# A change to a kernel

A Trainium2 kernel in raw Bass. Each change is traced through the code before it is run; then its result is given, and at the end why.

## The inputs

From the reference program:

~~~python
D_MODEL = 1024
BATCH = 1
SEQ = 512
DEPTH = 1
MIX_WIDTH = D_MODEL
POOL_WIDTH = D_MODEL // 4
POOL_WINDOWS = (2, 4, 8, 16)
POOL_GROUP = POOL_WIDTH // len(POOL_WINDOWS)
HEAD_DIM = 64
ATTN_WIDTH = MIX_WIDTH - POOL_WIDTH
N_HEADS = ATTN_WIDTH // HEAD_DIM
DILATED_CONFIGS = ((128, 1), (512, 4), (2048, 16))
BLOCK = 128
ROPE_THETA = 10000.0
IN_WIDTH = POOL_WIDTH + 3 * ATTN_WIDTH
_FF_RAW = -(-8 * D_MODEL // 3)
D_FF = ((_FF_RAW + 255) // 256) * 256
EPS = 1e-6
DEPTH_2 = 2
CHUNK = 64
N_MIXERS = 2
RET_HEADS = 4
RET_QK_DIM = 256
RET_V_DIM = 512
RET_IN = 2 * RET_HEADS * RET_QK_DIM + 2 * RET_HEADS * RET_V_DIM
SB_HEADS = 16
SB_HEAD_DIM = D_MODEL // SB_HEADS
SB_QBLOCK = 128
FFN_HIDDEN = -(-(8 * D_MODEL) // (3 * 256)) * 256
N_RET = (DEPTH_2 + 1) // 2
N_SB = DEPTH_2 // 2
_drawn_inputs = setup_inputs
def setup_inputs(seed=0):
    out = dict(first_inputs(seed))
    for name, value in second_inputs(seed + 1).items():
        if name != "x":
            out[name + "_2"] = value
    return out
def setup_inputs(seed=0):
    import zlib
    import numpy as np
    out = dict(_drawn_inputs(seed))
    spreads = {}
    factors = {'mix_norm_2': 3.348,
     'ffn_norm_2': 4.622,
     'ret_out_norm_2': 7.667,
     'sb_q_norm_2': 99.496,
     'sb_k_norm_2': 99.315}
    for name, (base, spread) in spreads.items():
        noise = np.random.default_rng([zlib.crc32(name.encode()), seed]).standard_normal(out[name].shape)
        drawn = base * np.exp(spread * noise) if base else spread * noise
        out[name] = __import__('jax').numpy.asarray(drawn.astype(out[name].dtype))
    for name, factor in factors.items():
        out[name] = (out[name] * factor).astype(out[name].dtype)
    return out
~~~

## The kernel

This version passes the check below. Parts that the changes do not touch are left out, as marked.

~~~python
from contextlib import ExitStack
import numpy as np
import concourse.bass as bass
from concourse import mybir
P = 128
T = 512
D = 1024
DC = D // P
FF = 2816
FC = FF // P
HALF = FC // 2
SEVEN = (7, 8, 8)
# ... lines 13 to 19 left out
RET_H, RET_QT, RET_VT = 4, 2, 4
PAIRS3 = 8
TB = T // P
# ... lines 23 to 27 left out
LOG_EXP = "natural_log_exp_and_others"
# ... lines 29 to 47 left out
G_RET = G_POOL + POOL_TILES
G_Q = G_RET + RET_H * RET_VT
G_K = G_Q + 1
G_EPS = G_K + 1
G_COLS = G_EPS + 1
WIDE = 1280
T_AT = [0, 512, 1024, 896]
S_AT = [896, 1024, 512, 0]
def t_width(block):
    return T - P * block
def s_width(block):
    return P * (block + 1)
class Unit:
    def __init__(self, first, i=0, step=0):
# ... lines 62 to 64 left out
        self.first = first
# ... lines 66 to 74 left out
        self.eng, self.sem, self.base, self.n, self.start = eng, sem, 0, 0, 0
    def at(self, index, per, but=0):
        self.n = 0
        self.base = index * per + (self.start - but)
    def end(self, count=None):
# ... lines 80 to 86 left out
def build(nc, ins, out_t):
    ctx = ExitStack()
    with ctx:
        def alloc(stack, name, shape, dt=F32):
            return stack.enter_context(nc.sbuf_tensor(name, shape, dt))
        def sb(name, shape, dt=F32):
            return alloc(ctx, name, shape, dt)
        def sem(name):
            return ctx.enter_context(nc.semaphore(name))
        def scratch(tensors):
            with ExitStack() as stack:
                return [alloc(stack, *t) for t in tensors]
        X = sb("X", [P, DC, T])
        HH = sb("HH", [P, DC, T], F32R)
        HL = sb("HL", [P, DC, T], F32R)
# ... lines 102 to 104 left out
        RB = sb("RB", [P, T])
        ACC = sb("ACC", [P, T])
        SQ = scratch([(f"SQ{s}", [P, T]) for s in range(2)])
        ACCH, ACCL = scratch([("ACCH", [P, T], F32R), ("ACCL", [P, T], F32R)])
        sb("SQ_SPACE", [P, 2 * T])
        GAINS = sb("GAINS", [P, G_COLS])
        RBT = sb("RBT", [P, TB])
        IDENT = sb("IDENT", [P, P])
# ... lines 113 to 115 left out
        MH, _, ML, G1, SG, U1, _, F = scratch([
            ("MH", [P, FC, T], F32R), ("PAST_MH", [P, 128]), ("ML", [P, FC, T], F32R), ("G1", [P, T]), ("SG", [P, T]),
            ("U1", [P, T]), ("HD_SPACE", [P, T]), ("F", [P, DC, T])])
        TH, _, SH7, SL7, _, HD, _, S3, TL, R = scratch([
# ... lines 120 to 122 left out
        TB22, _, SUMS7, _, _, _, TSUM = scratch([
            ("TB22", [P, 4, T // 2]), ("UP_TO_SL7", [P, 6 * T + 16 + 28 * P]), ("SUMS7", [P, 28, P]), ("UP_TO_HD", [P, 112]),
            ("HD_TILES", [P, FC * T]), ("G1_TO_S3", [P, 4 * T]), ("TSUM", [P, 16, T // 2])])
        _, RAW3, WH3, _, WL3 = scratch([("TILES_H", [P, FC - 4, T]), ("RAW3", [P, DC, P]), ("WH3", [P, DC, P], F32R),
                                        ("TILES_L", [P, (FC - 2) * T + 128]), ("WL3", [P, DC, P], F32R)])
        _, RAW7 = scratch([("TILES_M1H", [P, DC * T]), ("RAW7", [P, DC, P])])
        _, RAW5 = scratch([("UP_TO_PR", [P, 26 * T]), ("RAW5", [P, DC, P])])
        _, RAW6 = scratch([("ALL_TILES", [P, 2 * FC * T + 128]), ("RAW6", [P, HALF, P])])
# ... lines 131 to 154 left out
        M2H, M2L, CS2, SN2, DECAY, QT2, KT2, SC2, _, O2, SG2, TA, TC, SH = scratch([
# ... lines 156 to 159 left out
        _, QL, KL, SL, VL = scratch([
            ("UP_TO_QT2", [P, 35 * T]), ("QL", [P, RET_QT, T], F32R), ("KL", [P, RET_QT, T], F32R),
            ("SL", [P, WIDE], F32R), ("VL", [P, TB, T], F32R)])
        _, VH, _, QH, KH = scratch([
# ... lines 164 to 184 stand in the diff
        SUMS = {1: 1, 3: 2, 5: 3, 6: 4, 7: 5}
        MEANS = {0: 1, 2: 2, 4: 3, 5: 4, 6: 5, 7: 6}
# ... lines 187 to 190 left out
        B = [ctx.enter_context(nc.psum_tensor(f"B{n}", [P, T], F32)) for n in range(8)]
# ... lines 192 to 255 left out
        s_act = sem("scalar_steps")
        def gain(base, c):
            return GAINS[:, bass.ds(c + base, 1)]
        def wait_unit(eng, u):
            eng.wait_ge(s_unit, u.index + 1)
        def split_hi(act, u, chunks):
            if not chunks:
                return
            raw, wh, _ = place(u, chunks)
            act.wait_ge(s_raw[u.s], u.m * 16 + 16)
            if isinstance(u.m, int) and u.index in OWN:
                act.wait_ge(s_unit, OWN_FREE[u.index])
            elif not (isinstance(u.m, int) and u.index < 2):
                act.wait_ge(s_hi_used, u.index + 1 - back(u))
            if isinstance(u.m, int) and u.index == 4:
                act.wait_ge(s_lo, 3)
            act.copy(wh, raw).then_inc(s_hi, 1)
        def use_unit(pe, u, bank, chunks, xh, xl, k0=0, start=True, stop=True, before=None):
# ... lines 274 to 279 left out
        def high_part(pe, u, bank, chunks, xh, xl, k0=0, start=True, halfway=None, at=DC // 2):
            wh = WH[u.s]
            pe.wait_ge(s_hi, u.index + 1)
# ... lines 283 to 288 stand in the diff
        def low_part(pe, u, bank, chunks, xh, k0=0, stop=True):
            wl = WL[u.s]
# ... lines 291 to 295 left out
        def start_unit(pe, u, bank, chunks, xh, xl, before, k0=0, start=True):
# ... lines 297 to 307 left out
        def some_chunks(pe, u, bank, which, xh, xl, before, weights=None):
# ... lines 309 to 317 left out
        def finish_unit(pe, u, bank, chunks, xh, xl, before, k0=0, stop=True, weights=None):
# ... lines 319 to 381 left out
        r_sum_lo = sem("r_sum_lo")
        r_mean = sem("r_mean_ready")
# ... lines 384 to 391 stand in the diff
        b_sqh = sem("b_squares_hi")
        b_sql = sem("b_squares_lo")
        b_mean = sem("b_qk_mean")
        b_rq = sem("b_qk_rnorm")
        b_qk = sem("b_qk_ready")
        b_vs = sem("b_v_scaled")
# ... lines 398 to 424 stand in the diff
                if isinstance(u.m, int) and (u.index in OWN or u.index in BACK):
                    sp.wait_ge(s_raw[u.s], u.m * 16)
                if not (isinstance(u.m, int) and (u.index < 2 or u.index in OWN)):
                    sp.wait_ge(s_lo, u.index + 1 - back(u))
                sp.dma_start(place(u, chunks)[0], source).then_inc(s_raw[u.s], 16)
            at = {False: 0, True: 0}
            first = 0
            for count, chunks, large in STRETCHES:
                stream = ins["w_large" if large else "w_small"].rearrange("u p (c n) -> u p c n", c=chunks)
                start = 0
                if first == 0:
                    sp.dma_start(GAINS[:], ins["gains"]).then_inc(s_gains, 16)
# ... lines 437 to 465 left out
                if first == U_RET:
                    for n in range(2):
                        load_unit(Unit(first + n), stream[at[large] + n], chunks)
                    start = 1
                if first == U_SB:
# ... lines 471 to 477 stand in the diff
                    start = (U_LAST - U_SB) // 2 + 1
                if start < count // 2:
                    with sp.Fori(start, count // 2) as i:
# ... lines 481 to 484 left out
            for c in range(DC - 1):
                sp.wait_ge(s_taken, 8 * 5 + c + 1)
                sp.dma_start(out_t[:, c, :], X[:, c, :]).then_inc(s_out, 16)
            sp.wait_ge(s_taken, 8 * 5 + DC)
            sp.dma_start(out_t[:, DC - 1, SECOND], X[:, DC - 1, SECOND]).then_inc(s_out, 16)
            sp.wait_ge(s_out, 16 * DC + 16)
        @block.gpsimd
        def _(pool):
# ... lines 493 to 508 left out
            for count, chunks in stretches:
# ... lines 510 to 530 left out
                if first == U_SB + 2:
                    pool.wait_ge(b_sql, 1)
                    split_lo(Unit(U_SB + 2), chunks)
                    pool.wait_ge(b_qk, 2)
                    split_lo(Unit(U_SB + 3), chunks)
                    start = 1
# ... lines 537 to 543 stand in the diff
                if start < count // 2:
# ... lines 545 to 549 left out
        def _(pe):
            def mean_of_sum(n):
                if n == 0:
                    pe.wait_ge(s_sq_used, DC)
                    pe.matmul(B[7][:], MEAN[:], ACC[:], start=True, stop=True).then_inc(s_mean, 1)
# ... lines 555 to 561 left out
            def last_by_halves(n, t, units, chunks, xh, xl, banks, means):
                outs = [(B[b][:, 0:T // 2], half) for b, half in zip(banks, (FIRST, SECOND))]
                mean_first, mean_second = (B[b][:, 0:T // 2] for b in means)
                for u in units[:-1]:
                    _, wh, wl = place(u, chunks)
# ... lines 567 to 578 left out
                _, wh, wl = place(u, chunks)
# ... lines 580 to 778 left out
            def some_out(b, which):
                if 0 in which:
                    if b == 0:
                        pe.wait_ge(a_vs, PAIRS1)
                    else:
                        pe.wait_ge(a_v, PAIRS1)
                some_chunks(pe, Unit(U_OUT1 + b), B[b][:], which, M1H, M1L, ready_m1)
# ... lines 786 to 914 left out
            def head_mean(h):
                if isinstance(h, int):
                    pe.wait_ge(r_acc, h * 3 + 3)
                    pe.matmul(B[7][:], MEAN[:], ACC[:], start=True, stop=True).then_inc(r_mean, 1)
                    return
                pe.wait_ge(r_sum_lo, h + 1)
                pe.matmul(B[7][:], MEANR[:], ACCH[:], start=True, stop=False)
                pe.matmul(B[7][:], MEANR[:], ACCL[:], start=False, stop=True).then_inc(r_mean, 1)
# ... lines 923 to 1069 left out
            def some_out(b, which):
                if 0 in which:
                    if b == 0:
                        pe.wait_ge(b_v, PAIRS3)
                    else:
                        pe.wait_ge(b_rq, PAIRS3 * 2)
                some_chunks(pe, Unit(U_OUT3 + b), B[b][:], which, M3H, M3L, ready_m3)
# ... lines 1077 to 1083 stand in the diff
                    pe.matmul(B[5][:], WH4[:, c, :], M3L[:, c, :], start=False, stop=False)
            def third_lo(which):
                pe.wait_ge(s_lo, U_LAST + 1)
                for c in which:
                    pe.matmul(B[5][:], WL4[:, c, :], M3H[:, c, :], start=False, stop=False)
            def finish_out(b):
                finish_unit(pe, Unit(U_OUT3 + b), B[b][:], DC, M3H, M3L, ready_m3)
            def stick_stage(j, jp, a, ap):
                u = None if j is None else Unit(U_SB + 3 * jp, j[1], 6)
                jj = None if j is None else j[0]
                first = isinstance(jj, int) and jj == 0
# ... lines 1095 to 1145 stand in the diff
                        pe.wait_ge(b_rq, jj * 2 + 1)
                    for sb_ in range(TB):
# ... lines 1148 to 1154 stand in the diff
                    pe.wait_ge(b_vs, jj + 1)
                    for tb in range(TB):
                        mm = pe.transpose(B[0][:, P * tb:P * tb + P], V3[:, P * tb:P * tb + P], IDENT[:])
                    mm.then_inc(b_vt, 1)
# ... lines 1159 to 1184 stand in the diff
                    finish_unit(pe, Unit(U_LAST), B[5][:], DC, M3H, M3L, ready_m3, weights=(WH4, WL4))
                else:
                    if first:
                        pe.wait_ge(s_taken, 8 * 4 - 1)
                        use_unit(pe, u, B[0][:], DC, HH, HL, before=ready_h(4))
                        mean_of_sum(6)
                    else:
# ... lines 1192 to 1212 stand in the diff
                        turn_v()
                        z(Z_ORDER[4:])
# ... lines 1215 to 1226 left out
        def _(act):
            EPSC = GAINS[:, G_EPS:G_EPS + 1]
# ... lines 1229 to 1242 left out
            def input_block(f):
                g_ffn = (G_FFN1, G_FFN2, G_FFN3)[f]
                for c in range(4):
                    act.activation(TB22[:, c, :], X[:, 4 + c, SECOND], ACT.Copy,
                                   scale=gain(g_ffn, 4 + c)).then_inc(t_b22, 1)
# ... lines 1248 to 1514 left out
                def copy_v():
                    act.wait_ge(a_vt, a + 1)
                    act.copy(VN1[:, ap, :, :], B[1][:].rearrange("p (t d) -> p t d", t=TB)).then_inc(a_v, 1)
# ... lines 1518 to 1578 left out
            def ret_head(h):
# ... lines 1580 to 1582 left out
                def copy_v(tb):
                    act.activation(VH[:, tb, :], B[tb][:], ACT.Copy, scale=RBT[:, tb:tb + 1]).then_inc(r_v, 1)
# ... lines 1585 to 1637 left out
            sum_hi(5)
# ... lines 1639 to 1697 stand in the diff
                        act.wait_ge(b_sql, jj * 2 + n)
                    act.activation(SQ3[:], QS[:, n, :], ACT.Square).then_inc(b_sq, 1)
                    act.wait_ge(b_sq, jj * 2 + n + 1)
                    if not (first and n == 0):
                        act.wait_ge(b_mean, jj * 2 + n)
                    act.copy(SQH[:], SQ3[:]).then_inc(b_sqh, 1)
                def mixed_hi(a):
# ... lines 1705 to 1767 stand in the diff
                stick_stage((i * 2 + 2, i + 1), 0, i * 2 + 1, 1)
                stick_stage((i * 2 + 3, i + 1), 1, i * 2 + 2, 0)
            last_hi()
            stick_stage(None, None, PAIRS3 - 1, 1)
# ... lines 1772 to 1779 left out
        def _(dve):
# ... lines 1781 to 1866 left out
                def weights(u):
                    dve.wait_ge(s_hi, u.index + 1)
                    dve.wait_ge(s_unit, u.index - 1)
                    raw, wh, wl = place(u)
                    dve.tensor_tensor(wl, raw, wh.bitcast(F32), ALU.subtract).then_inc(s_lo, 1)
# ... lines 1872 to 2182 left out
                def scale_v():
                    wait_unit(dve, u + 2)
                    if j:
                        dve.wait_ge(a_vt, j)
                    dve.tensor_tensor(V1[:], B[0][:], RB[:], ALU.mult).then_inc(a_vs, 1)
                def mixed_lo(a):
                    dve.wait_ge(s_m_hi, PAIR_DONE[a])
                    dst = a + POOL_TILES
                    dve.tensor_tensor(M1L[:, dst, :], B[7][:], M1H[:, dst, :].bitcast(F32),
                                      ALU.subtract).then_inc(s_m, 1)
# ... lines 2193 to 2293 left out
            def ret_head(h):
# ... lines 2295 to 2326 left out
                def scale(n, bank, dst, done):
# ... lines 2328 to 2378 left out
            rnorm(6)
            def stick_stage(j, jp, a, ap):
# ... lines 2381 to 2434 stand in the diff
                def scale_qk(n):
                    wait_unit(dve, u + n)
                    if not first:
                        dve.wait_ge(b_qk, jj * 2 + n - 1)
                    dve.tensor_tensor(QS[:, n, :], B[n][:], RB[:], ALU.mult).then_inc(b_qs, 1)
                def squares_lo(n):
                    dve.wait_ge(b_sqh, jj * 2 + n + 1)
                    if not (first and n == 0):
                        dve.wait_ge(b_mean, jj * 2 + n)
                    dve.tensor_tensor(SQL[:], SQ3[:], SQH[:].bitcast(F32), ALU.subtract).then_inc(b_sql, 1)
                def norm_qk(n):
                    dve.wait_ge(b_rq, jj * 2 + n + 1)
                    dve.wait_ge(b_qs, jj * 2 + n + 1)
# ... lines 2448 to 2511 stand in the diff
                stick_stage((i * 2 + 3, i + 1), 1, i * 2 + 2, 0)
            stick_stage(None, None, PAIRS3 - 1, 1)
# ... lines 2514 to 2518 left out
def tables():
# ... lines 2520 to 2531 left out
        branches += (dist >= 0) & (dist % dilation == 0)
    out["bias"] = np.where(branches > 0, 8.0 * np.log(np.maximum(branches, 1)), -1e30)
# ... lines 2534 to 2542 stand in the diff
    return {k: np.ascontiguousarray(v, np.float32) for k, v in out.items()}
def unit_tiles(w):
    k, n = w.shape
    return w.reshape(k // P, P, n // P, P).transpose(2, 1, 0, 3)
def halves(tiles):
    n, _, k, _ = tiles.shape
    return tiles.reshape(n, P, 2, k // 2, P).transpose(0, 2, 1, 3, 4).reshape(2 * n, P, k // 2, P)
def interleaved(*parts):
    return np.stack(parts, axis=1).reshape(-1, *parts[0].shape[1:])
# ... lines 2552 to 2595 left out
def kernel(**inputs):
# ... lines 2597 to 2601 left out
    ins = {k.removeprefix("in_"): nc.dram_tensor(k, a.shape, mybir.dt.from_np(a.dtype), kind="ExternalInput").ap()
# ... lines 2603 to 2608 left out
~~~

## The check

Each version is built for the chip and then run in the instruction-level simulator with its race detector on. The run must end, and the outputs must be finite and agree with the reference within bounds. A version can fail by a data race, a semaphore race, a deadlock, NaN or inf, wrong values, a read of memory that it has not written, or a refusal by the build. The simulator fills memory that was never written with NaN and refuses most reads of bytes that still belong to an earlier tile.

## Change 1, to the kernel above

~~~diff
--- before.py
+++ after.py
@@ -164,21 +164,15 @@
             ("HEADS_0_TO_2_H", [P, 12 * T]), ("VH", [P, TB, T], F32R), ("HEADS_0_TO_2_L", [P, 12 * T]),
             ("QH", [P, RET_QT, T], F32R), ("KH", [P, RET_QT, T], F32R)])
         SQ4, = scratch([("SQ4", [P, DC, T])])
-        XH_AT = 2 * T + 2 * TB * P + 2 * T + 2 * T + T + 5 * 2 * WIDE + 3 * P
-        (M3H, M3L, QT3, KT3, VN3, QS, SQH, SQL, RQ, ZS, LG, SP, SPH, SPL, LATER, ALL, HEADMEAN, XH, XL) = scratch([
+        (M3H, M3L, QT3, KT3, VN3, QS, SQH, SQL, RQ, STAY, BETA, ONES, PT3, HEADMEAN, HEADMEAN32, RAW4, WH4, WL4, LEFT) = scratch([
             ("M3H", [P, DC, T], F32R), ("M3L", [P, DC, T], F32R), ("QT3", [P, 2, T]), ("KT3", [P, 2, T]),
             ("VN3", [P, 2, TB, P]), ("QS", [P, 2, T]), ("SQH", [P, T], F32R), ("SQL", [P, T], F32R),
-            ("RQ", [P, T]), ("ZS", [P, 2, WIDE]),
-            ("LG", [P, 2, WIDE]), ("SP", [P, 2, WIDE]), ("SPH", [P, 2, WIDE], F32R), ("SPL", [P, 2, WIDE], F32R),
-            ("LATER", [P, P], F32R), ("ALL", [P, P], F32R),
-            ("HEADMEAN", [P, P], F32R), ("XH", [P, 2, 640], F32R), ("XL", [P, 2, 640], F32R)])
-        _, WL4, _, RAW4, _, WH4, _ = scratch([
-            ("TILES_3", [P, 2 * DC, T]), ("WL4", [P, DC, P], F32R), ("UP_TO_XH", [P, XH_AT]),
-            ("RAW4", [P, DC, P]), ("PAST_RAW4", [P, 2 * P]), ("WH4", [P, DC, P], F32R), ("PAST_WH4", [P, 2 * P])])
+            ("RQ", [P, 2, T]), ("STAY", [P, 2, WIDE]), ("BETA", [P, 2, WIDE]), ("ONES", [P, WIDE]), ("PT3", [P, 2, WIDE]),
+            ("HEADMEAN", [P, P], F32R), ("HEADMEAN32", [P, P]), ("RAW4", [P, DC, P]), ("WH4", [P, DC, P], F32R),
+            ("WL4", [P, DC, P], F32R), ("LEFT", [P, 2, WIDE + 8])])
         U_LAST = U_OUT3 + 2
-        MASK, V3, SQ3 = ACC, SQ[0], SQ[1]
+        MASK, V3, SQ3 = ACC[:, 0:2 * P], SQ[0], SQ[1]
         GS, US, CW = ACC, SQ[0], SQ[1][:, 0:T // 2]
-        TRI32, HEADMEAN32 = ZS[:, 0, 0:2 * P], ZS[:, 0, 2 * P:3 * P]
         CONSTS = [(IDENT[:], "ident"), (MEAN[:], "mean"), (BIAS[:], "bias"), (CS1[:], "cos1"), (SN1[:], "sin1"),
                   (INV[:], "inv_counts"), (WPOOL[:], "w_pool")]
         N_CONST = len(CONSTS)
@@ -283,6 +277,8 @@
             for c in range(chunks):
                 if halfway is not None and c == at:
                     halfway()
+                if isinstance(at, tuple) and c in at:
+                    halfway(c)
                 pe.matmul(bank, wh[:, c, :], xh[:, k0 + c, :], start=(start and c == 0), stop=False)
                 mm = pe.matmul(bank, wh[:, c, :], xl[:, k0 + c, :], start=False, stop=False)
             mm.then_inc(s_hi_used, 1)
@@ -384,8 +380,9 @@
         r_root = sem("r_root_ready")
         r_ro = sem("r_rnorm_ready")
         r_p = sem("r_products_ready")
-        b_tab = sem("b_tables_landed")
-        b_tri = sem("b_tables_copied")
+        b_tab = sem("b_head_means_landed")
+        b_hm = sem("b_head_means_rounded")
+        b_ones = sem("b_row_ends_ready")
         b_mask = sem("b_mask_landed")
         b_qs = sem("b_qk_scaled")
         b_sq = sem("b_qk_squared")
@@ -398,27 +395,22 @@
         b_vt = sem("b_v_turned")
         b_v = sem("b_v_ready")
         b_z = sem("b_z_ready")
-        b_zs = sem("b_z_copied")
-        b_abs = sem("b_abs_ready")
-        b_ex = sem("b_exp_ready")
-        b_lg = sem("b_log_ready")
-        b_sp = sem("b_softplus_ready")
-        b_hi = sem("b_softplus_hi")
-        b_lo = sem("b_softplus_lo")
-        b_sum = sem("b_softplus_blocks_added")
-        b_xhi = sem("b_added_hi")
-        b_xlo = sem("b_added_lo")
-        b_later = sem("b_later_ready")
-        b_arg = sem("b_exponent_ready")
+        b_masked = sem("b_z_masked")
+        b_stay = sem("b_stay_ready")
+        b_beta = sem("b_beta_ready")
+        b_left = sem("b_products_ready")
         b_w = sem("b_weights_ready")
+        b_turned = sem("b_weights_turned")
+        b_pt_dve = sem("b_weights_copied_vector")
+        b_pt_act = sem("b_weights_copied_scalar")
         b_pv = sem("b_values_summed")
         TAKEN = 4
         SUM_BANKS = (0, 4, 5, 6)
-        LATER_AT = ((2, 3, (4, 0)), (5, 6, (4, 256)))
-        Z_ORDER = ((0, 0, 2, 0), (1, 0, 5, 0), (0, 2, 4, 0), (1, 1, 6, 0), (0, 1, 3, 0), (1, 2, 4, 256), (0, 3, 3, 384),
-                   (1, 3, 6, 384))
-        LATER_PIECES = (((2, 0, 0, 512), (3, 0, 512, 512), (4, 0, 1024, 256)),
-                        ((5, 0, 0, 512), (6, 0, 512, 512), (4, 256, 1024, 256)))
+        ROW_ENDS = (511, 895, 1023, 1279)
+        Z_ORDER = ((0, 3, 2, 0), (1, 3, 5, 0), (0, 1, 4, 0), (1, 2, 6, 0), (0, 2, 3, 0), (1, 1, 4, 256), (0, 0, 3, 384),
+                   (1, 0, 6, 384))
+        def z_pieces(h):
+            return ((0, B[(2, 5)[h]][:]), (1024, B[4][:, 256 * h:256 * h + 256]), (512, B[(3, 6)[h]][:]))
         @block.sync
         def _(sp):
             def load_unit(u, source, chunks):
@@ -471,7 +463,6 @@
                     with sp.Fori(start, (U_LAST - U_SB) // 2) as i:
                         for n in range(2):
                             load_unit(Unit(first + n, i, 2), stream[i * 2 + (at[large] + n)], chunks)
-                    sp.wait_ge(b_later, (2 * PAIRS3 - 2) * 3)
                     sp.wait_ge(s_raw[0], Unit(U_LAST - 2).m * 16 + 16)
                     sp.dma_start(RAW4[:], stream[at[large] + U_LAST - U_SB]).then_inc(s_raw[0], 16)
                     load_unit(Unit(U_LAST + 1), stream[at[large] + U_LAST + 1 - U_SB], chunks)
@@ -537,7 +528,7 @@
                 if first == U_LAST:
                     pool.wait_ge(s_hi, Unit(U_LAST).index + 1)
                     pool.wait_ge(b_z, 8 * PAIRS3)
-                    pool.wait_ge(b_lo, 2 * PAIRS3)
+                    pool.wait_ge(b_w, 2 * PAIRS3)
                     pool.tensor_tensor(WL4[:], RAW4[:], WH4[:].bitcast(F32), ALU.subtract).then_inc(s_lo, 1)
                     split_lo(Unit(U_LAST + 1), chunks)
                     start = 1
@@ -1077,7 +1068,7 @@
             def third_hi(which):
                 for c in which:
                     if c == 0:
-                        pe.wait_ge(b_zs, 8 * PAIRS3 - 3)
+                        pe.wait_ge(b_beta, 6 * PAIRS3 - 2)
                         pe.wait_ge(s_hi, U_LAST + 1)
                     ready_m3(c)
                     pe.matmul(B[5][:], WH4[:, c, :], M3H[:, c, :], start=(c == 0), stop=False)
@@ -1095,51 +1086,33 @@
                 first_a = isinstance(a, int) and a == 0
                 def z(order):
                     pe.wait_ge(b_qk, jj * 2 + 2)
-                    for h, sb_, bank, at in order:
-                        w = t_width(sb_)
+                    if a is not None:
+                        pe.wait_ge(b_pt_dve, a * 4 + 4)
+                        pe.wait_ge(b_pt_act, a * 2 + 2)
+                    for h, tb, bank, at in order:
+                        w = s_width(tb)
                         r = slice(64 * h, 64 * h + 64)
-                        if a is not None and (h, sb_) in ((0, 0), (1, 0), (0, 2)):
-                            pe.wait_ge(b_arg, a * 6 + {(0, 0): 1, (1, 0): 4, (0, 2): 6}[h, sb_])
                         if h == 1 and bank == 4:
                             pe.wait_ge(b_z, jj * 8 + 3)
-                        pe.matmul(B[bank][:, at:at + w], KT3[r, jp, P * sb_:P * sb_ + P], QT3[r, jp, P * sb_:T],
+                        pe.matmul(B[bank][:, at:at + w], QT3[r, jp, P * tb:P * tb + P], KT3[r, jp, 0:w],
                                   start=True, stop=True).then_inc(b_z, 1)
-                def later(h):
+                def turn(h):
                     hd = a * 2 + h
-                    pe.wait_ge(b_lo, hd + 1)
-                    pe.wait_ge(b_zs, a * 8 + 8)
-                    def add(weights, bank, o, at, w, start=False, stop=False, parts=(SPH, SPL)):
-                        for n, part in enumerate(parts):
-                            mm = pe.matmul(B[bank][:, o:o + w], weights, part[:, h, at:at + w],
-                                           start=(start and n == 0), stop=(stop and n == 1), skip_group_check=True)
-                        return mm
-                    (b0, b1, (b2, o2)) = LATER_AT[h]
+                    pe.wait_ge(b_w, hd + 1)
+                    full, rest = ((2, 3), (5, 6))[h]
                     if j is None and h == 1:
-                        b0, b1 = LATER_AT[0][:2]
-                        pe.wait_ge(b_arg, hd * 3 - 2)
-                    add(LATER[:], b0, 0, T_AT[0], 512, start=True)
-                    if j is not None:
-                        pe.wait_ge(b_xlo, hd * 2 + 1)
-                        add(ALL[:], b0, P, 0, 384, stop=True, parts=(XH, XL)).then_inc(b_later, 1)
-                    else:
-                        add(ALL[:], b0, P, T_AT[1], 384)
-                        add(ALL[:], b0, 256, T_AT[2], 256)
-                        add(ALL[:], b0, 384, T_AT[3], P, stop=True).then_inc(b_later, 1)
-                    if j is None and h == 1:
-                        pe.wait_ge(b_arg, hd * 3 - 1)
-                    add(LATER[:], b1, 0, T_AT[1], 512, start=True)
-                    if j is not None:
-                        pe.wait_ge(b_xlo, hd * 2 + 2)
-                        add(ALL[:], b1, P, 384, 256, stop=True, parts=(XH, XL)).then_inc(b_later, 1)
-                    else:
-                        add(ALL[:], b1, P, T_AT[2], 256)
-                        add(ALL[:], b1, 256, T_AT[3], P, stop=True).then_inc(b_later, 1)
-                    if h == 1:
-                        pe.wait_ge(b_arg, hd * 3)
-                    add(LATER[:], b2, o2, T_AT[2], 256, start=True)
-                    add(ALL[:], b2, o2 + P, T_AT[3], P, stop=True).then_inc(b_later, 1)
+                        full, rest = 6, 3
+                        pe.wait_ge(b_pt_dve, a * 4 + 2)
+                    for blocks in (((0, full, 0),), ((1, rest, 0), (3, rest, 384)), ((2, 4, 256 * h),)):
+                        for sb_, bank, at in blocks:
+                            for tb in range(sb_, TB):
+                                col = S_AT[tb] + P * sb_
+                                o = at + P * (tb - sb_)
+                                mm = pe.transpose(B[bank][:, o:o + P], BETA[:, h, col:col + P], IDENT[:])
+                        mm.then_inc(b_turned, 1)
                 def values():
-                    pe.wait_ge(b_w, a * 2 + 2)
+                    pe.wait_ge(b_pt_dve, a * 4 + 4)
+                    pe.wait_ge(b_pt_act, a * 2 + 2)
                     pe.wait_ge(b_v, a + 1)
                     pe.wait_ge(s_m, a + M_BASE[4])
                     if j is not None:
@@ -1148,7 +1121,7 @@
                         w = t_width(sb_)
                         for h in range(2):
                             mm = pe.matmul(B[7][64 * h:64 * h + 64, P * sb_:T], VN3[:, ap, sb_, 64 * h:64 * h + 64],
-                                           LG[:, h, T_AT[sb_]:T_AT[sb_] + w], start=(sb_ == 0),
+                                           PT3[:, h, T_AT[sb_]:T_AT[sb_] + w], start=(sb_ == 0),
                                            stop=(sb_ == TB - 1), skip_group_check=True)
                     mm.then_inc(b_pv, 1)
                 def turn_v():
@@ -1159,26 +1132,22 @@
                 def head_mean(n, bank):
                     pe.wait_ge(b_sql, jj * 2 + n + 1)
                     if first:
-                        pe.wait_ge(b_tri, 3)
+                        pe.wait_ge(b_hm, 1)
                     if a is not None:
                         pe.wait_ge(s_m, a + M_BASE[4])
                     pe.matmul(B[bank][:], HEADMEAN[:], SQH[:], start=True, stop=False)
                     pe.matmul(B[bank][:], HEADMEAN[:], SQL[:], start=False, stop=True).then_inc(b_mean, 1)
                 if j is None:
                     some_out(0, range(0, 6))
+                    turn(0)
                     some_out(1, range(0, 5))
                     some_out(0, range(6, 7))
-                    some_out(1, range(5, 6))
-                    later(0)
-                    some_out(1, range(6, 7))
+                    turn(1)
+                    some_out(1, range(5, 7))
                     third_hi(range(0, 3))
-                    later(1)
-                    third_hi(range(3, 5))
-                    third_lo(range(0, 3))
                     values()
-                    third_lo(range(3, 5))
-                    third_hi(range(5, 7))
-                    third_lo(range(5, 6))
+                    third_hi(range(3, 7))
+                    third_lo(range(0, 6))
                     finish_out(0)
                     finish_out(1)
                     third_lo(range(6, 7))
@@ -1192,21 +1161,22 @@
                         pe.wait_ge(b_v, jj)
                         use_unit(pe, u, B[0][:], DC, HH, HL)
                         pe.wait_ge(b_rq, jj * 2)
+                    if a is not None:
+                        turn(0)
                     use_unit(pe, u + 1, B[1][:], DC, HH, HL)
                     if a is None:
                         head_mean(0, 7)
                     pe.wait_ge(b_qs, jj * 2 + 1)
                     if a is not None:
-                        high_part(pe, u + 2, B[0][:], DC, HH, HL, halfway=lambda: head_mean(0, 7))
-                        later(0)
-                        head_mean(1, 1)
+                        turn(1)
+                        high_part(pe, u + 2, B[0][:], DC, HH, HL, halfway=lambda c: head_mean(*((0, 7) if c == 2 else (1, 1))),
+                                  at=(2, 6))
                     else:
                         high_part(pe, u + 2, B[0][:], DC, HH, HL, halfway=lambda: head_mean(1, 1), at=6)
                     low_part(pe, u + 2, B[0][:], DC, HH)
                     if a is not None:
-                        later(1)
+                        z(Z_ORDER)
                         turn_v()
-                        z(Z_ORDER)
                         values()
                     else:
                         z(Z_ORDER[:4])
@@ -1639,59 +1609,43 @@
             root(5)
             ffn(1, U_FFN2, HALF)
             outputs(3, 6, U_DOWN2, 2, HALF, DC, gain_next=G_MIX3)
-            act.dma_start(TRI32, ins["tri"]).then_inc(b_tab, 16)
-            act.dma_start(HEADMEAN32, ins["headmean"]).then_inc(b_tab, 16)
+            act.dma_start(HEADMEAN32[:], ins["headmean"]).then_inc(b_tab, 16)
             sum_hi(6)
             root(6)
-            act.wait_ge(b_tab, 32)
-            act.copy(LATER[:], TRI32[:, 0:P]).then_inc(b_tri, 1)
-            act.copy(ALL[:], TRI32[:, P:2 * P]).then_inc(b_tri, 1)
-            act.copy(HEADMEAN[:], HEADMEAN32).then_inc(b_tri, 1)
+            act.wait_ge(b_tab, 16)
+            act.copy(HEADMEAN[:], HEADMEAN32[:]).then_inc(b_hm, 1)
             act.wait_ge(s_rb, 7)
-            act.dma_start(MASK[:], ins["mask"]).then_inc(b_mask, 16)
+            act.dma_start(MASK, ins["mask"]).then_inc(b_mask, 16)
             def stick_stage(j, jp, a, ap):
                 u = None if j is None else Unit(U_SB + 3 * jp, j[1], 6)
                 jj = None if j is None else j[0]
                 first = isinstance(jj, int) and jj == 0
                 first_a = isinstance(a, int) and a == 0
-                def abs_term(h):
-                    act.wait_ge(b_zs, a * 8 + (4 * h + 4))
+                def stay(h):
+                    for (at, z), masked in zip(z_pieces(h), ((1, 3, 4), (2, 3, 5))[h]):
+                        act.wait_ge(b_masked, a * 5 + masked)
+                        if not first_a:
+                            act.wait_ge(b_left, a * 2 + h - 1)
+                        w = z.shape[-1]
+                        act.activation(STAY[:, h, at:at + w], z, ACT.Sigmoid, scale=-0.125).then_inc(b_stay, 1)
+                def beta(h):
                     if not first_a:
-                        act.wait_ge(b_xlo, a * 4 + (2 * h - 2))
-                    act.activation(SP[:, h, :], ZS[:, h, :], ACT.Abs).then_inc(b_abs, 1)
-                def exp_term(h):
-                    hd = a * 2 + h
-                    act.wait_ge(b_abs, hd + 1)
-                    act.activation(SP[:, h, :], SP[:, h, :], ACT.Exp, scale=-1.0 if j is not None else 1.0)\
-                       .then_inc(b_ex, 1)
-                def log_term(h):
-                    act.wait_ge(b_ex, a * 2 + h + 1)
+                        act.wait_ge(b_turned, a * 6 + 3 * h - 3)
+                    for at, z in z_pieces(h):
+                        w = z.shape[-1]
+                        act.activation(BETA[:, h, at:at + w], z, ACT.Sigmoid, scale=0.125).then_inc(b_beta, 1)
+                def copy_turned():
+                    hd = a * 2 + 1
                     if not first_a:
                         act.wait_ge(b_pv, a)
-                    act.activation(LG[:, h, :], SP[:, h, :], ACT.Ln, bias=1.0).then_inc(b_lg, 1)
-                def softplus_hi(h):
-                    hd = a * 2 + h
-                    act.wait_ge(b_sp, hd + 1)
-                    if not first_a:
-                        act.wait_ge(b_later, hd * 3 - 3)
-                    act.copy(SPH[:, h, :], SP[:, h, :]).then_inc(b_hi, 1)
-                def added_hi(h):
-                    hd = a * 2 + h
-                    act.wait_ge(b_sum, hd * 2 + 2)
-                    if not first_a:
-                        act.wait_ge(b_later, hd * 3 - 3)
-                    act.copy(XH[:, h, 0:384], SP[:, h, 512:896]).then_inc(b_xhi, 1)
-                    act.copy(XH[:, h, 384:640], SP[:, h, 1024:1280]).then_inc(b_xhi, 1)
-                def weights(h):
-                    hd = a * 2 + h
-                    if j is None:
-                        for n, (_, _, at, w) in enumerate(LATER_PIECES[h]):
-                            act.wait_ge(b_arg, hd * 3 + n + 1)
-                            ins_ = act.activation(LG[:, h, at:at + w], LG[:, h, at:at + w], ACT.Exp)
-                        ins_.then_inc(b_w, 1)
-                        return
-                    act.wait_ge(b_arg, hd * 3 + 3)
-                    act.activation(LG[:, h, :], LG[:, h, :], ACT.Exp).then_inc(b_w, 1)
+                    act.wait_ge(b_turned, hd * 3 + 1)
+                    act.copy(PT3[:, 1, 0:512], B[5][:]).then_inc(b_pt_act, 1)
+                    act.wait_ge(b_turned, hd * 3 + 3)
+                    act.copy(PT3[:, 1, 1024:1280], B[4][:, 256:512]).then_inc(b_pt_act, 1)
+                def last_turned(h):
+                    act.wait_ge(b_pv, a)
+                    act.wait_ge(b_turned, (a * 2 + h) * 3 + 3)
+                    act.copy(PT3[:, h, 1024:1280], B[4][:, 256 * h:256 * h + 256]).then_inc(b_pt_act, 1)
                 def squares(n):
                     act.wait_ge(b_qs, jj * 2 + n + 1)
                     if not (first and n == 0):
@@ -1705,63 +1659,43 @@
                     act.wait_ge(b_pv, a + 1)
                     act.copy(M3H[:, a, :], B[7][:]).then_inc(s_m_hi, 1)
                 def copy_v():
-                    act.wait_ge(b_vt, jj + 1)
-                    act.copy(VN3[:, jp, :, :], B[0][:].rearrange("p (t d) -> p t d", t=TB)).then_inc(b_v, 1)
+                    act.wait_ge(b_vt, a + 1)
+                    act.copy(VN3[:, ap, :, :], B[0][:].rearrange("p (t d) -> p t d", t=TB)).then_inc(b_v, 1)
                 if a is not None:
-                    if j is not None:
-                        abs_term(0)
+                    act.preload_act_table(ACT.Sigmoid)
+                    stay(0)
+                    beta(0)
+                    copy_v()
+                    stay(1)
                     if not first_a:
                         mixed_hi(a - 1)
-                    exp_term(0)
-                    log_term(0)
+                    beta(1)
                 if j is not None:
                     split_hi(act, u + 2, DC)
-                if a is not None:
-                    if j is not None:
-                        abs_term(1)
-                        softplus_hi(0)
-                        exp_term(1)
-                        squares(0)
-                        log_term(1)
-                        added_hi(0)
-                    else:
-                        exp_term(1)
-                        softplus_hi(0)
-                        log_term(1)
-                    softplus_hi(1)
+                    if a is not None:
+                        act.preload_act_table_set(LOG_EXP)
+                    squares(0)
+                    split_hi(act, u + 3, DC)
+                    squares(1)
+                    if a is not None:
+                        copy_turned()
+                    rn(0, jj, first)
+                    rn(1, jj, first)
+                    split_hi(act, u + 4, DC)
                 else:
-                    squares(0)
-                if j is not None:
-                    squares(1)
-                    rn(0, jj, first)
-                    if a is not None:
-                        added_hi(1)
-                        rn(1, jj, first)
-                        weights(0)
-                        split_hi(act, u + 3, DC)
-                        copy_v()
-                        weights(1)
-                        split_hi(act, u + 4, DC)
-                    else:
-                        rn(1, jj, first)
-                        split_hi(act, u + 3, DC)
-                        split_hi(act, u + 4, DC)
-                        copy_v()
-                else:
-                    weights(0)
-                    weights(1)
+                    last_turned(0)
+                    last_turned(1)
                     mixed_hi(a)
             def last_hi():
                 act.wait_ge(s_raw[0], Unit(U_LAST).m * 16 + 16)
-                act.wait_ge(b_later, (2 * PAIRS3 - 2) * 3)
                 act.copy(WH4[:], RAW4[:]).then_inc(s_hi, 1)
             def rn(n, jj, first):
                 act.wait_ge(b_mean, jj * 2 + n + 1)
-                if not (first and n == 0):
-                    act.wait_ge(b_qk, jj * 2 + n)
-                act.activation(RQ[:], B[(7, 1)[n]][:], ACT.Ln, bias=EPSC).then_inc(s_act, 1)
+                if not first:
+                    act.wait_ge(b_qk, jj * 2 + n - 1)
+                act.activation(RQ[:, n, :], B[(7, 1)[n]][:], ACT.Ln, bias=EPSC).then_inc(s_act, 1)
                 act.wait_ge(s_act, jj * 2 + n + 1)
-                act.activation(RQ[:], RQ[:], ACT.Exp, scale=-0.5).then_inc(b_rq, 1)
+                act.activation(RQ[:, n, :], RQ[:, n, :], ACT.Exp, scale=-0.5).then_inc(b_rq, 1)
             stick_stage((0, 0), 0, None, None)
             stick_stage((1, 0), 1, 0, 0)
             with act.Fori(0, PAIRS3 // 2 - 1) as i:
@@ -2381,54 +2315,31 @@
                 u = None if j is None else Unit(U_SB + 3 * jp, j[1], 6)
                 jj = None if j is None else j[0]
                 first = isinstance(jj, int) and jj == 0
-                def take_z(h):
-                    full, rest = ((2, 3), (5, 6))[h]
-                    for n, (sb_, bank, at) in enumerate(((0, full, 0), (1, rest, 0), (3, rest, 384), (2, 4, 256 * h))):
-                        w = t_width(sb_)
-                        if h == 0 and n < 2:
-                            dve.wait_ge(b_z, a * 8 + (8 if n else 1))
-                        dve.scalar_tensor_tensor(out=ZS[:, h, T_AT[sb_]:T_AT[sb_] + w], in0=B[bank][:, at:at + w],
-                                                 scalar=0.125, in1=MASK[:, 0:w], op0=ALU.mult,
-                                                 op1=ALU.add).then_inc(b_zs, 1)
-                def negabs(h):
-                    dve.wait_ge(b_zs, a * 8 + (4 * h + 4))
+                def mask_z():
+                    both = MASK.rearrange("p (h n) -> p h n", h=2)
+                    for n, z, mask in ((1, B[2][:, 384:512], MASK[:, 0:P]), (2, B[5][:, 384:512], MASK[:, 0:P]),
+                                       (6, B[4][:].rearrange("p (h n) -> p h n", h=2)[:, :, P:2 * P], both),
+                                       (7, B[3][:, 256:512], MASK), (8, B[6][:, 256:512], MASK)):
+                        dve.wait_ge(b_z, a * 8 + n)
+                        dve.tensor_tensor(z, z, mask, ALU.add).then_inc(b_masked, 1)
+                def products(h):
+                    dve.wait_ge(b_stay, a * 6 + (3 * h + 3))
+                    dve.tensor_tensor_scan(LEFT[:, h, WIDE - 1::-1], STAY[:, h, ::-1], ONES[:, ::-1], 1.0, ALU.mult,
+                                           ALU.max).then_inc(b_left, 1)
+                def weights(h):
+                    hd = a * 2 + h
+                    dve.wait_ge(b_beta, a * 6 + (3 * h + 3))
+                    dve.wait_ge(b_left, hd + 1)
+                    dve.tensor_tensor(BETA[:, h, :], BETA[:, h, :], LEFT[:, h, 1:WIDE + 1], ALU.mult).then_inc(b_w, 1)
+                def copy_turned(h, pieces):
                     if not (isinstance(a, int) and a == 0):
-                        dve.wait_ge(b_xlo, a * 4 + (2 * h - 2))
-                    dve.scalar_tensor_tensor(out=SP[:, h, :], in0=ZS[:, h, :], scalar=-1.0, in1=ZS[:, h, :],
-                                             op0=ALU.mult, op1=ALU.min).then_inc(b_abs, 1)
-                def softplus(h):
-                    hd = a * 2 + h
-                    dve.wait_ge(b_lg, hd + 1)
-                    dve.scalar_tensor_tensor(out=SP[:, h, :], in0=ZS[:, h, :], scalar=0.0, in1=LG[:, h, :],
-                                             op0=ALU.max, op1=ALU.add).then_inc(b_sp, 1)
-                def softplus_lo(h):
-                    hd = a * 2 + h
-                    dve.wait_ge(b_hi, hd + 1)
-                    dve.tensor_tensor(SPL[:, h, :], SP[:, h, :], SPH[:, h, :].bitcast(F32),
-                                      ALU.subtract).then_inc(b_lo, 1)
-                def add_blocks(h):
-                    hd = a * 2 + h
-                    dve.wait_ge(b_lo, hd + 1)
-                    dve.tensor_tensor(SP[:, h, 1152:1280], SP[:, h, 1152:1280], SP[:, h, 896:1024],
-                                      ALU.add).then_inc(b_sum, 1)
-                    dve.wait_ge(b_sum, hd * 2 + 1)
-                    dve.tensor_tensor(SP[:, h, 640:896], SP[:, h, 640:896], SP[:, h, 1024:1280],
-                                      ALU.add).then_inc(b_sum, 1)
-                def added_lo(h):
-                    hd = a * 2 + h
-                    for n, (to, at, w) in enumerate(((0, 512, 384), (384, 1024, 256))):
-                        dve.wait_ge(b_xhi, hd * 2 + n + 1)
-                        dve.tensor_tensor(XL[:, h, to:to + w], SP[:, h, at:at + w],
-                                          XH[:, h, to:to + w].bitcast(F32), ALU.subtract).then_inc(b_xlo, 1)
-                def exponent(h, pieces):
-                    hd = a * 2 + h
+                        dve.wait_ge(b_pv, a)
                     for n in pieces:
-                        bank, o, at, w = LATER_PIECES[h][n]
-                        if j is None and n < 2:
-                            bank = LATER_PIECES[0][n][0]
-                        dve.wait_ge(b_later, hd * 3 + n + 1)
-                        dve.tensor_tensor(LG[:, h, at:at + w], ZS[:, h, at:at + w], B[bank][:, o:o + w],
-                                          ALU.subtract).then_inc(b_arg, 1)
+                        at, bank, o, w = ((0, (2, 5)[h], 0, 512), (512, (3, 6)[h], 0, 512), (1024, 4, 256 * h, 256))[n]
+                        if j is None and h == 1:
+                            bank = (6, 3)[n]
+                        dve.wait_ge(b_turned, a * 6 + (3 * h + n + 1))
+                        dve.tensor_copy(PT3[:, h, at:at + w], B[bank][:, o:o + w]).then_inc(b_pt_dve, 1)
                 def mixed_lo(a):
                     dve.wait_ge(s_m_hi, a + (M_BASE[4] + 1))
                     dve.tensor_tensor(M3L[:, a, :], B[7][:], M3H[:, a, :].bitcast(F32), ALU.subtract).then_inc(s_m, 1)
@@ -2448,64 +2359,52 @@
                     if not (isinstance(jj, int) and jj < 2):
                         dve.wait_ge(b_z, jj * 8 - 8)
                     dve.scalar_tensor_tensor(out=(QT3, KT3)[n][:, jp, :], in0=QS[:, n, :],
-                                             scalar=GAINS[:, G_Q + n:G_Q + n + 1], in1=RQ[:], op0=ALU.mult,
+                                             scalar=GAINS[:, G_Q + n:G_Q + n + 1], in1=RQ[:, n, :], op0=ALU.mult,
                                              op1=ALU.mult).then_inc(b_qk, 1)
+                def scale_v():
+                    wait_unit(dve, u + 2)
+                    if not first:
+                        dve.wait_ge(b_vt, jj)
+                    dve.tensor_tensor(V3[:], B[0][:], RB[:], ALU.mult).then_inc(b_vs, 1)
                 if a is None:
                     for n in range(2):
                         scale_qk(n)
                         squares_lo(n)
                     norm_qk(0)
-                elif j is not None:
-                    take_z(0)
-                    take_z(1)
-                    if not (isinstance(a, int) and a == 0):
-                        mixed_lo(a - 1)
-                    softplus(0)
-                    scale_qk(0)
-                    softplus_lo(0)
-                    add_blocks(0)
-                    squares_lo(0)
-                    softplus(1)
-                    scale_qk(1)
-                    added_lo(0)
-                    softplus_lo(1)
-                    if isinstance(a, int) and a == 0:
-                        squares_lo(1)
-                        add_blocks(1)
-                    else:
-                        add_blocks(1)
-                        squares_lo(1)
-                    norm_qk(0)
-                    added_lo(1)
-                else:
-                    take_z(0)
-                    take_z(1)
-                    negabs(0)
-                    negabs(1)
+                    norm_qk(1)
+                    scale_v()
+                    return
+                mask_z()
+                products(0)
+                weights(0)
+                products(1)
+                if not (isinstance(a, int) and a == 0):
                     mixed_lo(a - 1)
-                    softplus(0)
-                    softplus_lo(0)
-                    softplus(1)
-                    exponent(0, range(1))
-                    softplus_lo(1)
-                    exponent(0, range(1, 2))
-                if a is not None:
-                    exponent(0, range(3) if j is not None else range(2, 3))
-                if j is not None and a is None:
-                    norm_qk(1)
-                if j is not None:
-                    wait_unit(dve, u + 2)
-                    if not first:
-                        dve.wait_ge(b_vt, jj)
-                    dve.tensor_tensor(V3[:], B[0][:], RB[:], ALU.mult).then_inc(b_vs, 1)
-                if j is not None and a is not None:
-                    norm_qk(1)
-                if a is not None:
-                    exponent(1, range(3))
-                    if j is None:
-                        mixed_lo(a)
+                if j is None:
+                    weights(1)
+                    copy_turned(0, range(2))
+                    copy_turned(1, range(2))
+                    mixed_lo(a)
+                    return
+                scale_qk(0)
+                weights(1)
+                copy_turned(0, range(3))
+                squares_lo(0)
+                scale_qk(1)
+                copy_turned(1, range(1, 2))
+                squares_lo(1)
+                norm_qk(0)
+                norm_qk(1)
+                scale_v()
+            for h in range(2):
+                dve.memset(LEFT[:, h, WIDE:WIDE + 8], 1.0).then_inc(b_ones, 1)
+            dve.memset(ONES[:], 0.0).then_inc(b_ones, 1)
+            dve.wait_ge(b_ones, 3)
+            for end in ROW_ENDS:
+                dve.memset(ONES[:, end:end + 1], 1.0).then_inc(b_ones, 1)
             stick_stage((0, 0), 0, None, None)
             dve.wait_ge(b_mask, 16)
+            dve.wait_ge(b_ones, 3 + len(ROW_ENDS))
             stick_stage((1, 0), 1, 0, 0)
             with dve.Fori(0, PAIRS3 // 2 - 1) as i:
                 stick_stage((i * 2 + 2, i + 1), 0, i * 2 + 1, 1)
@@ -2534,9 +2433,8 @@
     gamma = 1.0 - 2.0 ** (-5.0 - np.arange(RET_H))
     seen = (t // 64) >= (p // 64)
     out["decay"] = np.stack([np.where(seen, g ** np.abs(t - p) / 16.0, 0.0) for g in gamma])
-    out["mask"] = np.where(t > p, 0.0, -1e30)
+    out["mask"] = np.tile(np.where(np.arange(P)[None, :] < p, 0.0, -1e30), (1, 2))
     q = np.arange(P)[None, :]
-    out["tri"] = np.concatenate([(p >= q).astype(float), np.ones((P, P))], axis=1)
     out["headmean"] = np.where(p // 64 == q // 64, 1.0 / 64, 0.0)
     windows = np.array([[2, 8], [4, 16]])
     out["inv_counts"] = np.stack([1.0 / np.minimum(t + 1, windows[p // 64, n]) for n in range(POOL_TILES)], axis=1)
~~~

### Trace

1. The hunks in order.
 - Scratch: ZS, LG, SP, SPH, SPL, XH and XL go. STAY, BETA, ONES, PT3, LEFT and an RQ of two rows come. RAW4, WH4 and WL4 get space of their own. MASK becomes `ACC[:, 0:2 * P]`.
 - `high_part` accepts a tuple `at`.
 - Semaphores b_masked, b_stay, b_beta, b_left, b_turned, b_pt_dve and b_pt_act are new. Z_ORDER is rewritten and z_pieces is new.
 - Sync and pool: the b_later wait goes, and b_lo becomes b_w.
 - PE: z with queries on partitions, `turn(h)` by transposes, values from PT3, a new stage order.
 - Scalar: stay, beta, copy_turned, last_turned, copy_v moved one stage on.
 - Vector: mask_z, a scan, weights, copy_turned, memsets.
 - Tables: a new mask, and `tri` goes.

2. Space. In words: M3H and M3L 8192, QT3 to QS 4096, SQH and SQL 1024, RQ 1024, STAY and BETA 5120, ONES 1280, PT3 2560, the head means 256, the weight tiles 3072, LEFT 2576. The sum is 29200. The old list came to 27008 + 2560 = 29568, so the new one is smaller and fits.

3. Do the early writes hit live bytes? HEADMEAN32 lies at words 23424 to 23552, inside the FFN layout's SG. Its DMA follows `outputs(3, ...)`, whose down matmuls need the products made from SG. The memsets of ONES and LEFT follow `rnorm(6)`, after all outputs have been summed. The OWN table of raw tiles is left out, so its overlap cannot be settled here; nothing printed shows a fault.

4. Layout of z. S_AT gives tb3 at 0, tb2 at 512, tb0 at 896, tb1 at 1024, so the rows end at 511, 895, 1023 and 1279, as ROW_ENDS says. B2 holds tb3, B3 holds tb2 and tb0, B4[0:256] holds tb1. The diagonals are B2[384:512], B3[256:512] and B4[128:256], which mask_z masks at z counts 1, 7 and 6. Head 1 matches with 2, 8 and 6. Each addition has one PSUM input and a four-byte output, which is legal. Pieces and counts (1,3,4) and (2,3,5) agree.

5. The scan. Going backwards, state = max(stay * state, ONES). ONES is 1 at a row end, which resets the state; masked stay is 1. Weight k uses LEFT[k+1]; the last column reads LEFT[1280], which the memset fills. Past a row end beta is 0. The arithmetic is the stick-breaking product, and no word is read unwritten.

6. Deadlock? In a middle stage PE runs unit u, turn(0), unit u+1, waits for b_qs, then turn(1), then high_part with head means at c = 2 and 6, then z. DVE runs scale_qk(0) before weights(1), so b_qs arrives. Scalar splits u+2 before squares(0), and squares(1) needs only head_mean(0) and scale_qk(1). copy_turned needs turn(1), already issued. b_pt_dve gains 3 + 1 per stage and b_pt_act gains 2, matching `a * 4 + 4` and `a * 2 + 2`. In the last stage the DVE copies give 4 and last_turned gives 2. copy_v for a follows turn_v of the preceding stage. No cycle appears.

7. Reuse of SBUF tiles. STAY waits for b_left `a * 2 + h - 1`, BETA for b_turned `a * 6 + 3h - 3`, PT3 for b_pv. For a = 1, h = 0 these are 1, 3 and 1: the previous owners' readers. Final third_hi waits for b_beta 46 = 42 + 4, the last scalar read of B5. These close.

8. Bank 4 is shared by the two heads. Does turn(0) write it while Scalar still reads z of head 1? The only wait in turn(0) is `pe.wait_ge(b_w, hd + 1)`; for a = 0 that is b_w >= 1. It needs beta(0) and products(0). Scalar's order is stay(0), beta(0), copy_v, stay(1), beta(1). The PE waits before it, `b_v, jj` and `b_rq, jj * 2`, reach only as far as copy_v of this stage and rn of the previous one. Nothing orders the transposes into B4[0:256] with Scalar's reads of B4[256:512] in stay(1) and beta(1). The columns are disjoint, but the bank and all quadrants are the same. The Trainium skill's page "PSUM — Partial Sum Buffer" says that two engines on one bank and quadrant at once collide even at disjoint columns. The length of unit u may keep them apart in time, but no semaphore does.

9. The same question for turn(1). It waits for b_w >= a * 2 + 2. DVE issues weights(1) and only then `copy_turned(0, range(3))`, whose third piece reads B4[0:256]. turn(1)'s third block writes B4[256:512], and no b_pt_dve wait stands before it when j is not None. Both sides start from the same b_w increment. PE does eight transposes first and DVE two copies of 512 columns first, so they reach bank 4 at comparable times.

10. The removed `later` held the closing lines: `pe.wait_ge(b_zs, a * 8 + 8)` before any bank was overwritten, and `if h == 1: pe.wait_ge(b_arg, hd * 3)` just before head 1's half of bank 4. The second has no purpose for bytes, since its own half was already read; it separates the readers of the other half. The new code has no counterpart.

11. Further cases. DVE's third copy and Scalar's copy of B4[256:512], after b_turned `hd * 3 + 3`, have no mutual order. In the last stage last_turned(0) reads B4[0:256] while turn(1) may write the other half; its extra wait `b_pt_dve, a * 4 + 2` covers bank 3 only. In z, by contrast, all copies are awaited.

12. Weighing. Layout, arithmetic, counts and progress hold. What stays open is bank 4: PE against Scalar in turn(0), and PE against DVE in turn(1), from the stage with a = 0 on. The bytes are disjoint, so a byte-only view would be clean; by bank these are unordered accesses. The forecast is a PSUM bank conflict, with a real chance of a pass.

Verdict before the run: it fails with a data race (chance of passing: 42 in 100).

### Result

The version failed with a data race.

~~~text
PsumBankConflict: PSUM bank conflict (core 0): PE WRITE(B4) and the earlier Activation READ(B4) both use PSUM bank 4, partitions 0-31, and nothing orders them: the earlier instruction is Activation instruction #881 and engine PE is only synchronized with Activation instructions through #876.
Prior Instruction I-8468 : ACT Activation out=[dt.float32@BETA_set+2304:[[2560, 128], [1, 256]]] in=[dt.float32@B4_set+256:[[512, 128], [1, 256]], 0, 0.125, 0] func=ActivationFunctionType.Sigmoid  update:S[b_beta_ready]++1
Current Instruction I-5027 :  PE Matmult out=[dt.float32@B4_set:[[512, 128], [1, 128]]] in=[dt.float32@IDENT_set:[[128, 128], [1, 128]], dt.float32@BETA_set+768:[[2560, 128], [1, 128]]] start_tensor_calc=True stop_tensor_calc=True is_transpose=True tile_size=(128, 128) tile_position=(0, 0) 
~~~

## Trying a fix

Step 8 found it: PE's transpose into B4[0:256] against Activation #881, the second `beta(1)` read, BETA word 2304 = 1280 + 1024. `turn(0)` needs `b_beta` at `a * 6 + 5`. Steps 9 and 11 name the sister gaps: `turn(1)` needs `b_pt_dve`, or `b_pt_act` in the last stage.

~~~diff
--- before.py
+++ after.py
@@ -1105,4 +1105,11 @@
                         pe.wait_ge(b_pt_dve, a * 4 + 2)
                     for blocks in (((0, full, 0),), ((1, rest, 0), (3, rest, 384)), ((2, 4, 256 * h),)):
+                        if blocks[0][1] == 4:
+                            if h == 0:
+                                pe.wait_ge(b_beta, a * 6 + 5)
+                            elif j is not None:
+                                pe.wait_ge(b_pt_dve, a * 4 + 3)
+                            else:
+                                pe.wait_ge(b_pt_act, a * 2 + 1)
                         for sb_, bank, at in blocks:
                             for tb in range(sb_, TB):
~~~

Each bank 4 transpose block now follows the last reader of the other half. Scalar reaches `beta(1)` using only earlier PE work; the awaited copies need only `turn(0)` and `b_pv` of the preceding stage, so no cycle appears. Scalar's copy of B4[256:512] then also follows the vector copy through `b_turned`. Each awaited semaphore rises on one engine in order. The remaining risk is a fault hidden behind the first, perhaps in left-out lines or in the early writes of step 3. Chance of passing: 77 in 100.

The patched version passed the check.

The run confirms the patched version in the simulator; it was not run on a chip. The patch cures the fault with real orderings and undoes none of the change; it gives up overlap on bank 4. No run tested the `b_pt_dve` and `b_pt_act` waits alone. In the forecast, "need only `turn(0)` and `b_pv`" is false: the vector copy also stands behind `scale_qk(0)` and `weights(1)`.

## Why change 1 failed

The deciding rule is the message's own and that of the PSUM page: two engines on one bank and quadrant need an order, even at disjoint columns. Before the change `b_zs` at `a * 8 + 8`, and `b_arg` at `hd * 3` for head 1, supplied it. A chip would be harmed where the accesses overlap: the page measured `PSUM_COLLISION` and wrong data read. Whether they overlap in this kernel was not run.

The trace in hindsight. The forecast was right, and step 8 decided it with the reported pair.

Step 5 is false in "Past a row end beta is 0": beta is 0 at the end column itself (511), while 512 starts another block's unmasked keys. Step 11 is false in "covers bank 3 only": `a * 4 + 2` counts the copies from banks 2 and 3. Step 11 is also false in "have no mutual order": before `copy_turned`, Scalar runs `squares(1)`, which waits for `b_qs, jj * 2 + n + 1`, and the vector engine issues that `scale_qk(1)` after `copy_turned(0, range(3))`, so its third copy comes first.

Step 9 and the last-stage case of step 11 name further unordered pairs on bank 4. The failing run shows neither of them, and the patched version orders both. Step 3 rested on left-out FFN lines and the OWN table; the patched version's pass settles it for the simulator.

To carry over. When a rewrite changes which engines use a PSUM bank, list every engine's reads and writes in each bank and quadrant, whatever their columns, and find an order between any two engines there, direct or through other waits. A wait for one head's data does not by itself order the other head's readers.
